# A change to a kernel

A Trainium2 kernel in Tile for eight cores. Each change is traced through the code before it is run; then its result is given, and at the end why.

## The inputs

From the reference program:

~~~python
D_MODEL = 1024
BATCH = 1
SEQ = 1024
DEPTH = 1
CHUNK = 64
N_MEM = 256
EPS = 1e-6
GLA_HEADS = 4
GLA_DK = 64
GLA_DV = 128
GLA_WIDTH = GLA_HEADS * GLA_DV
GLA_KW = GLA_HEADS * GLA_DK
GATE_RANK = 16
GATE_TAU = 16.0
SG_WIDTH = D_MODEL - GLA_WIDTH
SG_GROUPS = 4
SG_GROUP_CH = SG_WIDTH // SG_GROUPS
SG_BLOCK = 128
X_HEADS = 4
X_HEAD_DIM = D_MODEL // X_HEADS
D_FF = -(-8 * D_MODEL // (3 * 256)) * 256
OFF_Q = 0
OFF_K = OFF_Q + GLA_KW
OFF_V = OFF_K + GLA_KW
OFF_G = OFF_V + GLA_WIDTH
OFF_A = OFF_G + GLA_WIDTH
OFF_U = OFF_A + GATE_RANK
OFF_SV = OFF_U + SG_WIDTH
D_IN = OFF_SV + SG_WIDTH
kernel_name = "hybrid_gla_gmlp_memxattn_sandwich"
_drawn_inputs = setup_float32
def setup_float32(seed: int = 0) -> dict:
    key = jax.random.key(0)
    ks = jax.random.split(key, 24)
    L = DEPTH
    def w(k, shape, fan_in):
        return jax.random.normal(k, shape, jnp.float32) * (fan_in ** -0.5)
    def gain(k, shape):
        return 1.0 + 0.02 * jax.random.normal(k, shape, jnp.float32)
    def small(k, shape):
        return 0.02 * jax.random.normal(k, shape, jnp.float32)
    return {
        "x": jax.random.normal(ks[0], (BATCH, SEQ, D_MODEL), jnp.float32),
        "mem": jax.random.normal(ks[1], (BATCH, N_MEM, D_MODEL), jnp.float32),
        "norm_mix_pre": gain(ks[2], (L, D_MODEL)),
        "w_in": w(ks[3], (L, D_MODEL, D_IN), D_MODEL),
        "w_gate_up": w(ks[4], (L, GATE_RANK, GLA_KW), GATE_RANK),
        "b_gate": 0.5 + 0.1 * jax.random.normal(ks[5], (L, GLA_KW), jnp.float32),
        "gla_onorm": gain(ks[6], (L, GLA_WIDTH)),
        "sg_ln_g": gain(ks[7], (L, SG_WIDTH)),
        "sg_ln_b": small(ks[8], (L, SG_WIDTH)),
        "w_spatial": 0.5 * w(ks[9], (L, SG_GROUPS, SG_BLOCK, SG_BLOCK), SG_BLOCK),
        "b_spatial": gain(ks[10], (L, SG_GROUPS, SG_BLOCK)),
        "w_out": w(ks[11], (L, GLA_WIDTH + SG_WIDTH, D_MODEL), GLA_WIDTH + SG_WIDTH),
        "norm_mix_post": gain(ks[12], (L, D_MODEL)),
        "norm_x_pre": gain(ks[13], (L, D_MODEL)),
        "norm_mem": gain(ks[14], (L, D_MODEL)),
        "w_xq": w(ks[15], (L, D_MODEL, D_MODEL), D_MODEL),
        "w_xkv": w(ks[16], (L, D_MODEL, 2 * D_MODEL), D_MODEL),
        "w_xo": w(ks[17], (L, D_MODEL, D_MODEL), D_MODEL),
        "norm_x_post": gain(ks[18], (L, D_MODEL)),
        "norm_ffn_pre": gain(ks[19], (L, D_MODEL)),
        "w_ffn_gu": w(ks[20], (L, D_MODEL, 2 * D_FF), D_MODEL),
        "w_ffn_down": w(ks[21], (L, D_FF, D_MODEL), D_FF),
        "norm_ffn_post": gain(ks[22], (L, D_MODEL)),
    }
def setup_float32(seed=0):
    import zlib
    import numpy as np
    out = dict(_drawn_inputs(seed))
    spreads = {}
    factors = {'gla_onorm': 5.458,
     'sg_ln_g': 8.0,
     'sg_ln_b': 8.0,
     'b_spatial': 5.197,
     'norm_mix_post': 3.613,
     'norm_x_pre': 4.205,
     'norm_mem': 2.992,
     'norm_x_post': 13.821,
     'norm_ffn_pre': 11.247,
     'norm_ffn_post': 22.961}
    for name, (base, spread) in spreads.items():
        noise = np.random.default_rng([zlib.crc32(name.encode()), seed]).standard_normal(out[name].shape)
        drawn = base * np.exp(spread * noise) if base else spread * noise
        out[name] = __import__('jax').numpy.asarray(drawn.astype(out[name].dtype))
    for name, factor in factors.items():
        out[name] = (out[name] * factor).astype(out[name].dtype)
    return out
def setup_inputs():
    return {k: jnp.asarray(v).astype(jnp.bfloat16) for k, v in setup_float32(0).items()}
~~~

## The kernel

This version passes the check below.

~~~python
import numpy as np
import concourse.bass as bass
from concourse import mybir
from concourse.libnrt import PhysicalAddress
from concourse.replica_groups import get_dma_mask_from_physical, logical_to_physical_core_id
BF = mybir.dt.bfloat16
F32 = mybir.dt.float32
F16 = mybir.dt.float16
AF = mybir.ActivationFunctionType
ALU = mybir.AluOpType
AX = mybir.AxisListType
ET = mybir.EngineType
ALL8 = ("core_a", "core_b", "hbm")
GROUPS = [list(range(8))]
EPS = 1e-6
FJ = 11
FF = FJ * 128
def input_shard_spec():
    return {
        "x": (None, ALL8, None),
        "w_ffn_down": (None, "hbm", None),
        "w_xkv": (None, None, ALL8),
    }
def _tables():
    t = np.arange(128)
    same = (t[:, None] // 64) == (t[None, :] // 64)
    mdec = (same & (t[:, None] > t[None, :])).astype(np.float32)
    ind = (t[:, None] // 64 == np.arange(2)[None, :]).astype(np.float32)
    cf = np.concatenate([mdec, ind], axis=1)
    ident = np.eye(128, dtype=np.float32)
    cb = ident
    rk = np.zeros((8, 128, 26), np.float32)
    for r in range(8):
        for j in range(8):
            rk[r, :, j] = 1.0 if (7 - j) < r else 0.0
        d = np.ones(8)
        d[0] = 0
        rk[r, :, 8:16] = d
        rk[r, :, 16:24] = d
        rk[r, :, 24] = 1.0 if r < 4 else 0.0
        rk[r, :, 25] = 1.0 if r >= 4 else 0.0
    return cf, cb, rk
def kernel(tc, ins, outs):
    nc = tc.nc
    cf_np, cb_np, rk_np = _tables()
    cf_d = nc.inline_tensor(cf_np, name="cf_tab")
    cb_d = nc.inline_tensor(cb_np.astype(mybir.dt.np(BF)), name="cb_tab")
    rk_d = nc.inline_tensor(rk_np, name="rk_tab")
    pid = nc.sync.partition_id()
    half = pid % 2
    with tc.sbuf_pool(name="sb", bufs=1) as sb, tc.psum_pool(name="pp", bufs=1) as pp:
        with tc.manual_schedule(engines={ET.PE, ET.Activation, ET.DVE, ET.SP, ET.Pool}):
            _body(tc, nc, ins, outs[0], sb, pp, pid, half, cf_d, cb_d, rk_d)
def _body(tc, nc, ins, out, sb, pp, pid, half, cf_d, cb_d, rk_d):
    DEP = mybir.DependencyInfo(mybir.DependencyClass.Sync, mybir.DependencyReason.DATA)
    hold = [None]
    def T(shape, dt, name, tag=None, bufs=1):
        if tag is None:
            return sb.tile(shape, dt, name=name)
        return sb.tile(shape, dt, name=name, tag=tag, bufs=bufs)
    def PS(name="ps"):
        return pp.tile([128, 512], F32, tag="ps", name=name, bufs=5)
    def PT(name="pt", dt=F16):
        return pp.tile([128, 4 if dt == F32 else 8, 128], dt, tag="pt", name=name, bufs=2)
    def ld(dst, src):
        i = nc.sync.dma_start(out=dst, in_=src)
        if hold[0] is not None:
            tc.add_manual_dep(i.ins, hold[0].ins.name, DEP, reason="pace")
            hold[0] = None
        return i
    def ldg(dst, src):
        return nc.gpsimd.dma_start(out=dst, in_=src)
    V, A, G, P = nc.vector, nc.scalar, nc.gpsimd, nc.tensor
    zt = T([128, 512], BF, "zt")
    V.memset(zt[:], 0.0)
    on128 = T([128, 128], F16, "on128")
    V.memset(on128[:], 1.0)
    ones = T([1, 128], BF, "ones")
    V.memset(ones[:], 1.0)
    idle = pp.tile([128, 512], F32, tag="idle", name="idle", bufs=1)
    def warm(n):
        for _ in range(n):
            P.matmul(idle[:], zt[:, 0:128], zt[:], start=True, stop=True)
    st8 = T([128, 8, 260], F16, "st8")
    kv8 = T([128, 8, 512], F16, "kv8")
    cm1 = tc.collective(replica_groups=GROUPS, shared_outs=[st8[:], kv8[:]], sems=2)
    c1 = cm1.__enter__()
    x_t = T([128, 1024], BF, "x_t")
    idh = T([128, 128], F16, "idh")
    r0 = T([8, 128], BF, "r0")
    cb = T([128, 128], BF, "cb")
    cf = T([128, 130], F32, "cf")
    rk = T([128, 26], F32, "rk")
    rows = T([32, 128], BF, "rows")
    ld(x_t[:], ins["x"][0])
    ld(cb[:], cb_d[:, :])
    ld(r0[:], ins["norm_mix_pre"][0].rearrange("(a b) -> a b", b=128))
    winv = ins["w_in"][0].rearrange("(kt p) c -> p kt c", p=128)
    A0 = T([128, 2, 8, 512], BF, "A0", "A0", 1)
    A1 = T([128, 8192], BF, "A1", "A1", 1)
    A2 = T([128, 6144], BF, "A2", "A2", 1)
    def wload(t, c0, c1_):
        ld(t, winv[:, :, c0:c1_])
        return t
    def part(t, o, w):
        return t[:, o:o + 8 * w].rearrange("p (k c) -> p k c", k=8)
    w_a = wload(part(A2, 0, 256), 1536, 1792)
    w_gup = T([16, 256], BF, "w_gup")
    ld(w_gup[:], ins["w_gate_up"][0])
    grow = T([1, 768], BF, "grow")
    gro2 = A2[0:1, 4224:5760]
    ld(grow[:, 0:256], ins["b_gate"][0:1, :])
    ld(cf[:], cf_d[:, :])
    w_k = wload(part(A1, 0, 256), 256, 512)
    w_v = wload(A0[:, 0], 512, 1024)
    for i, (nm, n) in enumerate((("norm_x_pre", 8), ("norm_mem", 8), ("norm_ffn_pre", 8), ("gla_onorm", 4))):
        ldg(rows[8 * i:8 * i + n, :], ins[nm][0].rearrange("(a b) -> a b", b=128))
    ldg(rows[28:32, :], ins["b_spatial"][0])
    ldg(gro2[:, 0:512], ins["sg_ln_g"][0:1, :])
    ldg(gro2[:, 512:1024], ins["sg_ln_b"][0:1, :])
    ldg(gro2[:, 1024:1536], ins["norm_mix_post"][0:1, 0:512])
    ldg(grow[:, 256:768], ins["norm_mix_post"][0:1, 512:1024])
    ld(rk[:], rk_d[bass.ds(pid, 1), :, :].rearrange("o p f -> (o p) f"))
    mem = T([128, 2, 1024], BF, "mem", "m4", 3)
    ld(mem[:], ins["mem"][0].rearrange("(t p) d -> p t d", p=128))
    w_kv = T([128, 8, 256], BF, "w_kv")
    ld(w_kv[:], ins["w_xkv"][0].rearrange("(kt p) c -> p kt c", p=128))
    w_q = wload(part(A1, 2048, 256), 0, 256)
    w_g = A0[:, 1]
    wload(w_g[:, :, 0:256], 1024, 1280)
    ident = cb[:, 0:128]
    mdec = cf[:, 0:128]
    cind = cf[:, 128:130]
    mhalf = T([128, 4], F32, "mhalf")
    V.memset(mhalf[:], -0.5)
    B = T([128, 2, 8], F32, "B")
    V.memset(B[:], 0.0)
    junk = T([128, 1024], BF, "junk")
    A.preload_act_table_set("natural_log_exp_and_others")
    epst = T([128, 2], F32, "epst")
    V.memset(epst[:, 0:1], EPS)
    V.memset(epst[:, 1:2], 256.0 * EPS)
    def rstd(ss, name, scale, eps, w=1, on_pool=True):
        m = T([128, w], F32, name + "_m")
        (G if on_pool else V).tensor_scalar(m[:], ss, scale, eps, ALU.mult, ALU.add)
        r = T([128, w], F32, name + "_r")
        G.tensor_tensor(r[:], m[:], mhalf[:, 0:w], op=ALU.pow)
        return r
    logs = {}
    def rstd_a(ss, name, scale, bias, w=1, shift=0.0):
        m = T([128, w], F32, name + "_m")
        A.activation(m[:], ss, AF.Ln, bias=bias, scale=scale)
        r = T([128, w], F32, name + "_r")
        A.activation(r[:], m[:], AF.Exp, bias=shift, scale=-0.5)
        logs[name] = m
        return r
    V.tensor_copy(idh[:], ident)
    ssx = T([128, 1], F32, "ssx")
    A.activation(junk[:], x_t[:], AF.Square, accum_out=ssx[:])
    rx = rstd_a(ssx[:], "x", 1.0 / 1024, epst[:, 0:1])
    xn = T([128, 1024], F16, "xn", "t1", 1)
    V.tensor_scalar_mul(xn[:], x_t[:], rx[:])
    gcol0 = T([128, 8], F32, "gcol0")
    gps0 = PT("gps0", BF)
    warm(5)
    P.transpose(gps0[:, 0, 0:8], r0[:], ident[0:8, 0:8])
    warm(4)
    A.activation(gcol0[:], gps0[:, 0, 0:8], AF.Copy)
    gcol = T([128, 32], F32, "gcol")
    def bc(g, n, w=128):
        return g.unsqueeze(2).to_broadcast([128, n, w])
    def transpose_scaled(src, gap, dst, name, split=2):
        n = 8 // split
        for hh in range(split):
            p = PT(name)
            for k in range(n):
                kk = hh * n + k
                P.transpose(p[:, k, :], src[:, kk * 128:kk * 128 + 128], idh[:])
            V.tensor_tensor(dst[:, hh * n:hh * n + n, :], p[:, 0:n, :], bc(gap[:, hh * n:hh * n + n], n), op=ALU.mult)
    xT = T([128, 8, 128], F16, "xT", "xT", 3)
    transpose_scaled(xn, gcol0, xT, "xTp")
    warm(2)
    pa = PS("pa")
    for k in range(8):
        P.matmul(pa[0:16, 0:128], w_a[:, k, 0:16], xT[:, k, :], start=(k == 0), stop=(k == 7))
    alrT = T([16, 128], F16, "alrT")
    V.tensor_copy(alrT[:], pa[0:16, 0:128])
    warm(2)
    pz = PS("pz")
    P.matmul(pz[:, 0:256], ones[:], grow[:, 0:256], start=True, stop=False)
    P.matmul(pz[:, 0:256], alrT[:], w_gup[:], start=False, stop=True)
    pk = PS("pk")
    for k in range(8):
        P.matmul(pk[:, 0:256], xT[:, k, :], w_k[:, k, :], start=(k == 0), stop=(k == 7))
    az = T([128, 256], F32, "az")
    A.activation(az[:], pz[:, 0:256], AF.Abs)
    ez = T([128, 256], F32, "ez")
    A.activation(ez[:], az[:], AF.Exp, scale=-1.0)
    lz = T([128, 256], F32, "lz")
    A.activation(lz[:], ez[:], AF.Ln, bias=1.0)
    la = T([128, 256], F32, "la")
    V.scalar_tensor_tensor(la[:], pz[:, 0:256], 0.0, lz[:], ALU.min, ALU.subtract)
    pv = [PS("pv0"), PS("pv1")]
    for k in range(4):
        P.matmul(pv[0][:, 0:256], xT[:, k, :], w_v[:, k, 0:256], start=(k == 0), stop=False)
    gps = PT("gps", BF)
    P.transpose(gps[:, 0, 0:32], rows[:], ident[0:32, 0:32])
    V.tensor_copy(gcol[:], gps[:, 0, 0:32])
    pd = PS("pd")
    P.matmul(pd[:, 0:256], mdec, la[:], start=True, stop=True)
    for p in range(2):
        P.matmul(pd[:, 256 + 2 * p:258 + 2 * p], la[:, 128 * p:128 * p + 128], cind, start=True, stop=True)
    dec = T([128, 256], F32, "dec")
    A.activation(dec[:], pd[:, 0:256], AF.Exp, scale=1.0 / 16)
    kd = T([128, 256], F16, "kd")
    V.tensor_tensor(kd[:], pk[:, 0:256], dec[:], op=ALU.mult)
    ssm = T([128, 2], F32, "ssm")
    ac = T([128, 2, 2], F32, "ac")
    A.activation(ac[:].rearrange("p a b -> p (a b)"), pd[:, 256:260], AF.Exp, scale=1.0 / 16)
    A.activation(junk[:], mem[:, 0, :], AF.Square, accum_out=ssm[:, 0:1])
    st = T([128, 260], F16, "st")
    lat = T([128, 2, 2], F32, "lat")
    V.tensor_copy(lat[:].rearrange("p a b -> p (a b)"), pd[:, 256:260])
    lt = T([128, 2], F32, "lt")
    V.tensor_tensor(lt[:], lat[:, :, 0], lat[:, :, 1], op=ALU.add)
    V.tensor_copy(st[:, 256:258], lt[:])
    V.tensor_tensor(st[:, 258:260], lt[:], st[:, 256:258], op=ALU.subtract)
    atot = T([128, 2], F32, "atot")
    A.activation(atot[:], lt[:], AF.Exp, scale=1.0 / 16)
    for k in range(4, 8):
        P.matmul(pv[0][:, 0:256], xT[:, k, :], w_v[:, k, 0:256], start=False, stop=(k == 7))
    for k in range(8):
        P.matmul(pv[1][:, 0:256], xT[:, k, :], w_v[:, k, 256:512], start=(k == 0), stop=(k == 7))
    v = T([128, 512], F16, "v")
    A.activation(v[:, 0:256], pv[0][:, 0:256], AF.Copy)
    V.tensor_copy(v[:, 256:512], pv[1][:, 0:256])
    pu = [PS("pu0"), PS("pu1")]
    for c in range(2):
        for h in range(4):
            p, hh = h // 2, h % 2
            P.matmul(pu[c][64 * hh:64 * hh + 64, 128 * p:128 * p + 128],
                     kd[64 * c:64 * c + 64, 64 * h:64 * h + 64],
                     v[64 * c:64 * c + 64, 128 * h:128 * h + 128], start=True, stop=True)
    u0 = T([128, 256], F32, "u0")
    A.activation(u0[:], pu[0][:, 0:256], AF.Copy)
    A.activation(junk[:], mem[:, 1, :], AF.Square, accum_out=ssm[:, 1:2])
    for p in range(2):
        s = slice(128 * p, 128 * p + 128)
        last = V.scalar_tensor_tensor(st[:, s], u0[:, s], ac[:, p, 1:2], pu[1][:, s], ALU.mult, ALU.add)
    wkg = T([128, 8, 256], F16, "wkg")
    G.tensor_tensor(wkg[:, 0:4], w_kv[:, 0:4], bc(gcol[:, 8:12], 4, 256), op=ALU.mult)
    inc = c1.remote_dma_broadcast_einops(st8[:], st[:], remote_sem=c1.sems[0], repeat="R p f -> S p R f")
    c1.wait_inc(c1.sems[0], inc, acquire=[st8[:]])
    def bload(nm, n):
        t = T([128, n], BF, "b_" + nm)
        ld(t[:], ins[nm][0].partition_broadcast(128))
        return t
    def big(name, src, tag=None, bufs=1):
        vv = src.rearrange("(kt p) c -> p kt c", p=128)
        t = T([128, 2, 8, 512], BF, name, tag, bufs)
        for j in range(2):
            ld(t[:, j], vv[:, :, j * 512:(j + 1) * 512])
        return [t[:, 0], t[:, 1]]
    hold[0] = last
    w_sv = wload(part(A1, 4096, 512), 2064, 2576)
    wload(w_g[:, :, 256:512], 1280, 1536)
    ws = T([128, 4, 128], BF, "ws")
    ld(ws[:].rearrange("p q j -> p (q j)"), ins["w_spatial"][0].rearrange("g i j -> (g i j)").rearrange("(p c) -> p c", p=128))
    w_u1 = wload(part(A2, 2048, 272), 1792, 2064)
    w_o = big("w_o", ins["w_out"][0], "wo", 1)
    xqv = ins["w_xq"][0].rearrange("(kt p) c -> p kt c", p=128)
    w_xq = T([128, 2, 8, 512], BF, "w_xq", "xq", 1)
    for hb in range(2):
        ld(w_xq[:, hb], xqv[:, :, 512 * hb:512 * hb + 512])
    G.tensor_tensor(wkg[:, 4:8], w_kv[:, 4:8], bc(gcol[:, 12:16], 4, 256), op=ALU.mult)
    rm = rstd_a(ssm[:], "mem", 1.0 / 1024, epst[:, 0:1], w=2)
    memn = T([128, 2, 1024], F16, "memn", "m4", 3)
    memT = T([128, 8, 256], F16, "memT", "m4", 3)
    for t in range(2):
        V.tensor_scalar_mul(memn[:, t, :], mem[:, t, :], rm[:, t:t + 1])
    isc = T([128, 1], F32, "isc")
    V.reciprocal(isc[:], rx[:])
    V.tensor_scalar_add(isc[:], isc[:], 1.0)
    lnisc = T([128, 1], F32, "lnisc")
    A.activation(lnisc[:], isc[:], AF.Ln)
    pq = PS("pq")
    for p in range(2):
        for k in range(8):
            P.matmul(pq[:, 128 * p:128 * p + 128], w_q[:, k, 128 * p:128 * p + 128], xT[:, k, :], start=(k == 0), stop=(k == 7))
    def spread(dst, row):
        P.matmul(idle[:], ones[:], row, start=True, stop=True)
        return lambda e: e.activation(dst, idle[:], AF.Copy) if e is A else e.tensor_copy(dst, idle[:])
    lngb = T([128, 2, 512], BF, "lngb")
    gpm = T([128, 1024], BF, "gpm")
    mps = []
    for t in range(2):
        p = PT("memp")
        for k in range(8):
            P.transpose(p[:, k, :], memn[:, t, 128 * k:128 * k + 128], idh[:])
        mps.append(p)
    A.activation(memT[:, :, 0:128], mps[0][:], AF.Copy)
    A.activation(memT[:, :, 128:256], mps[1][:], AF.Copy)
    scl = T([128, 1], F32, "scl")
    V.reciprocal(scl[:], isc[:])
    qT = T([128, 2, 128], F16, "qT")
    V.tensor_copy(qT[:].rearrange("p a b -> p (a b)"), pq[:, 0:256])
    isc2 = T([128, 1], F32, "isc2")
    V.scalar_tensor_tensor(isc2[:], isc[:], 1.0 / 1024, isc[:], ALU.mult, ALU.mult)
    sx4 = T([128, 4], F32, "sx4")
    G.memset(sx4[:, 1:4], 0.0)
    V.scalar_tensor_tensor(sx4[:, 0:1], ssx[:], scl[:], scl[:], ALU.mult, ALU.mult)
    xs = T([128, 1024], F16, "xs")
    V.tensor_scalar_mul(xs[:], x_t[:], scl[:])
    lnscl = T([128, 1], F32, "lnscl")
    V.tensor_scalar_mul(lnscl[:], lnisc[:], -1.0)
    lnisc16 = T([128, 1], F32, "lnisc16")
    V.tensor_scalar_add(lnisc16[:], lnisc[:], -float(np.log(16.0)))
    spread(lngb[:, 0], gro2[:, 0:512])(V)
    pg = PS("pg")
    for k in range(8):
        P.matmul(pg[:, 0:256], xT[:, k, :], w_g[:, k, 0:256], start=(k == 0), stop=(k == 7))
    sp1 = spread(lngb[:, 1], gro2[:, 512:1024])
    pkk = PS("pkk")
    for t in range(2):
        for k in range(8):
            P.matmul(pkk[:, 256 * t:256 * t + 256], wkg[:, k, 128 * t:128 * t + 128], memT[:, k, :], start=(k == 0), stop=(k == 7))
    pu2 = PT("pu2", F32)[:].rearrange("p a b -> p (a b)")
    for k in range(8):
        P.matmul(pu2[:, 0:240], xT[:, k, :], w_a[:, k, 16:256], start=(k == 0), stop=(k == 7))
    kva = T([128, 512], F32, "kva")
    pkv = PS("pkv")
    def vcols(t):
        for k in range(8):
            P.matmul(pkv[:, 256 * t:256 * t + 256], memT[:, k, 128 * t:128 * t + 128], wkg[:, k, :], start=(k == 0), stop=(k == 7))
    lav = T([128, 8, 2], F32, "lav")
    V.tensor_tensor(lav[:], st8[:, :, 256:258], st8[:, :, 258:260], op=ALU.add)
    for p in range(2):
        V.tensor_tensor(B[:, p, 1:8], lav[:, 7:0:-1, p], rk[:, 0:7], op=ALU.mult)
    E = T([128, 16], F32, "E")
    V.tensor_tensor_scan(E[:], rk[:, 8:24], B[:].rearrange("p a b -> p (a b)"), 0.0, ALU.mult, ALU.add)
    W = T([128, 2, 8], F32, "W")
    A.activation(W[:].rearrange("p a b -> p (a b)"), E[:], AF.Exp, scale=1.0 / 16)
    A.preload_act_table_set("gelu_apprx_tanh_and_others")
    sp1(A)
    for p in range(2):
        V.tensor_tensor(W[:, p, :], W[:, p, :], rk[:, 0:8], op=ALU.mult)
    us = T([128, 7, 256], F16, "us", "us", 1)
    for j in range(7):
        for p in range(2):
            s = slice(128 * p, 128 * p + 128)
            (V if j < 6 else G).tensor_scalar_mul(us[:, j, s], st8[:, j, s], W[:, p, 7 - j:8 - j])
    psv = PS("psv")
    for k in range(8):
        P.matmul(psv[:], xT[:, k, :], w_sv[:, k, :], start=(k == 0), stop=(k == 7))
    sv = T([128, 512], F32, "sv", "t1", 1)
    A.activation(sv[:], psv[:], AF.Gelu_apprx_tanh)
    bs = T([128, 6], F32, "bs")
    V.bn_stats(bs[:], sv[:])
    ba = T([128, 2], F32, "ba")
    V.bn_aggr(ba[:], bs[:])
    rsv = rstd(ba[:, 1:2], "sv", 1.0, EPS)
    psin = PS("psin")
    for i, j in enumerate(range(7)):
        P.matmul(psin[:, 0:256], idh[:], us[:, j, :], start=(i == 0), stop=(i == 6))
    S = [T([128, 256], F16, "S0"), T([128, 256], F16, "S1")]
    for c in range(2):
        for p in range(2):
            s = slice(128 * p, 128 * p + 128)
            V.scalar_tensor_tensor(S[c][:, s], psin[:, s], ac[:, p, 0:1] if c == 0 else atot[:, p:p + 1],
                                   u0[:, s] if c == 0 else st[:, s], ALU.mult, ALU.add)
    nb = T([128, 1], F32, "nb")
    V.scalar_tensor_tensor(nb[:], ba[:, 0:1], -1.0, rsv[:], ALU.mult, ALU.mult)
    for k in range(8):
        P.matmul(pg[:, 256:512], xT[:, k, :], w_g[:, k, 256:512], start=(k == 0), stop=(k == 7))
    th = T([128, 512], F16, "th")
    A.activation(th[:], pg[:], AF.Tanh, scale=0.5)
    gs = T([128, 512], F16, "gs")
    pw = PT("pw", BF)
    for q in range(4):
        P.transpose(pw[:, q, :], ws[:, q, :], ident)
    wsT = T([128, 4, 32, 4], BF, "wsT")
    A.activation(wsT[:].rearrange("j g m q -> j q g m"), pw[:, 0:4, :].rearrange("j q (g m) -> j q g m", g=4), AF.Copy)
    G.memset(wsT[64:128, :, 0:16, :], 0.0)
    po = [PS("po0"), PS("po1")]
    for c in range(2):
        for h in range(4):
            p, hh = h // 2, h % 2
            P.matmul(po[hh][64 * c:64 * c + 64, 128 * p:128 * p + 128],
                     qT[64 * hh:64 * hh + 64, p, 64 * c:64 * c + 64],
                     S[c][64 * hh:64 * hh + 64, 128 * p:128 * p + 128], start=True, stop=True)
    svn = T([128, 512], F16, "svn")
    A.activation(svn[:], sv[:], AF.Identity, bias=nb[:], scale=rsv[:])
    sso = T([128, 4], F32, "sso")
    for h in range(4):
        p, hh = h // 2, h % 2
        A.activation(junk[:, 0:128], po[hh][:, 128 * p:128 * p + 128], AF.Square, accum_out=sso[:, h:h + 1])
    ro = rstd(sso[:], "o", 256.0 / (64.0 * 128.0), 256.0 * EPS, w=4)
    for k in range(8):
        P.matmul(pu2[:, 240:512], xT[:, k, :], w_u1[:, k, :], start=(k == 0), stop=(k == 7))
    ug = T([128, 512], F16, "ug")
    A.activation(ug[:], pu2, AF.Gelu_apprx_tanh)
    A.activation(kva[:], pkk[:], AF.Copy, scale=rk[:, 24:25])
    V.scalar_tensor_tensor(gs[:], th[:], 1.0, pg[:], ALU.add, ALU.mult)
    V.tensor_mul(svn[:], svn[:], lngb[:, 0])
    V.tensor_add(svn[:], svn[:], lngb[:, 1])
    spread(gpm[:, 0:512], gro2[:, 1024:1536])(A)
    vcols(0)
    mix = T([128, 1024], F16, "mix")
    mixT = T([128, 8, 128], F16, "mixT", "xT", 3)
    def gla(hs):
        for h in hs:
            p, hh = h // 2, h % 2
            V.scalar_tensor_tensor(mix[:, 128 * h:128 * h + 128], po[hh][:, 128 * p:128 * p + 128], ro[:, h:h + 1],
                                   gs[:, 128 * h:128 * h + 128], ALU.mult, ALU.mult)
    gla((0, 1))
    pzz = PS("pzz")
    for g in range(4):
        P.matmul(pzz[:, 128 * g:128 * g + 128], wsT[:, g].rearrange("j m q -> j (m q)"), svn[:, 128 * g:128 * g + 128], start=True, stop=True)
    vcols(1)
    for g in range(4):
        s = slice(128 * g, 128 * g + 128)
        V.scalar_tensor_tensor(mix[:, 512 + 128 * g:640 + 128 * g], pzz[:, s], gcol[:, 28 + g:29 + g], ug[:, s], ALU.add, ALU.mult)
    gla((2, 3))
    spread(gpm[:, 512:1024], grow[:, 256:768])(A)
    pm = PT("pm")
    for k in range(4, 8):
        P.transpose(pm[:, k, :], mix[:, 128 * k:128 * k + 128], idh[:])
    lasta = A.activation(mixT[:, 4:8, :], pm[:, 4:8, :], AF.Copy)
    pm2 = PT("pm2")
    for k in range(4):
        P.transpose(pm2[:, k, :], mix[:, 128 * k:128 * k + 128], idh[:])
    kv = T([128, 512], F16, "kv")
    lastkv = V.scalar_tensor_tensor(kv[:], pkv[:], rk[:, 25:26], kva[:], ALU.mult, ALU.add)
    V.tensor_tensor(mixT[:, 0:4, :], pm2[:, 0:4, :], bc(gcol[:, 24:28], 4), op=ALU.mult)
    inc = c1.remote_dma_broadcast_einops(kv8[:], kv[:], remote_sem=c1.sems[1], repeat="R p f -> S p R f")
    c1.wait_inc(c1.sems[1], inc, acquire=[kv8[:]])
    cm1.__exit__(None, None, None)
    A.preload_act_table_set("natural_log_exp_and_others")
    guv = ins["w_ffn_gu"][0].rearrange("(kt p) (s c) -> p kt s c", p=128, s=2)
    w_gu = []
    def guload(c, o, w):
        if o == 0:
            w_gu.append(T([128, 2, 8, 512 if c < 2 else 384], BF, f"w_gu{c}", f"A{c}", 1))
        for s in range(2):
            ld(w_gu[c][:, s, :, o:o + w], guv[:, :, s, bass.ds(half * FF + 512 * c + o, w)])
    cuts = ((0, 256), (256, 256), (512, 384), (896, 128))
    def proj(lhs, w, order):
        ps = []
        for a, n in cuts:
            p = PS("pj")
            for i, k in enumerate(order):
                P.matmul(p[:, 0:n], lhs[:, k, :], w[a // 512][:, k, a % 512:a % 512 + n], start=(i == 0), stop=(i == 7))
            ps.append(p)
        return ps
    class Norm:
        def __init__(self, ps, gb, base, sbase, name):
            self.base, self.sbase, self.name = base, sbase, name
            self.ss = T([128, 4], F32, name + "_ss")
            self.b = T([128, 4], F32, name + "_b")
            self.t = T([128, 1024], F16, name + "_t", "t1", 1)
            self.stt = T([128, 4], F32, name + "_stt")
            self.sxt = T([128, 4], F32, name + "_sxt")
            for i, (a, n) in enumerate(cuts):
                s = slice(a, a + n)
                A.activation(junk[:, s], ps[i][:, 0:n], AF.Square, accum_out=self.ss[:, i:i + 1])
                if i < 3:
                    G.tensor_scalar(self.b[:, i:i + 1], self.ss[:, i:i + 1], 1.0 / 1024, self.b[:, i - 1:i] if i else EPS, ALU.mult, ALU.add)
                V.tensor_mul(self.t[:, s], ps[i][:, 0:n], gb[:, s])
                if i < 2:
                    self.cross(i)
                    self.square(i)
            self.r = rstd_a(self.ss[:, 3:4], name, 1.0 / 1024, self.b[:, 2:3], shift=lnscl[:])
        def cross(self, i):
            s = slice(cuts[i][0], cuts[i][0] + cuts[i][1])
            V.scalar_tensor_tensor(mix[:, s], self.t[:, s], 2.0, self.base[:, s], ALU.mult, ALU.mult, accum_out=self.sxt[:, i:i + 1])
        def square(self, i):
            s = slice(cuts[i][0], cuts[i][0] + cuts[i][1])
            A.activation(junk[:, s], self.t[:, s], AF.Square, accum_out=self.stt[:, i:i + 1])
        def flip(self, pre, gap, dst):
            d = T([128, 128], F16, self.name + "_d")
            V.tensor_scalar_mul(d[:], idh[:], self.r[:])
            for hh in range(2):
                for k in range(4):
                    kk = 4 * hh + k
                    P.matmul(pre[hh][:, 128 * k:128 * k + 128], self.t[:, kk * 128:kk * 128 + 128], d[:], start=False, stop=(k == 3))
            self.cross(3)
            self.square(3)
            self.cross(2)
            self.square(2)
            V.tensor_tensor(dst[:, 0:4, :], pre[0][:].rearrange("p (a b) -> p a b", b=128), bc(gap[:, 0:4], 4), op=ALU.mult)
            for k in range(4):
                i = A.activation(dst[:, 4 + k, :], pre[1][:, 128 * k:128 * k + 128], AF.Copy, scale=gap[:, 4 + k:5 + k])
            self.sq = T([128, 5], F32, self.name + "_sq")
            V.scalar_tensor_tensor(self.sq[:, 0:4], self.stt[:], self.r[:], self.sxt[:], ALU.mult, ALU.add)
            V.scalar_tensor_tensor(self.sq[:, 0:4], self.sq[:, 0:4], self.r[:], self.sbase[:], ALU.mult, ALU.add, accum_out=self.sq[:, 4:5])
            return i
    def base_T(base, name):
        pre = []
        for hh in range(2):
            p = PS(name)
            for k in range(4):
                kk = 4 * hh + k
                P.matmul(p[:, 128 * k:128 * k + 128], base[:, kk * 128:kk * 128 + 128], idh[:], start=(k == 0), stop=False)
            pre.append(p)
        return pre
    pj = proj(mixT, w_o, (4, 5, 6, 7, 0, 1, 2, 3))
    x1p = base_T(xs, "x1p")
    warm(3)
    n1 = Norm(pj, gpm, xs, sx4, "x1")
    x1T = T([128, 8, 128], F16, "x1T", "xT", 3)
    n1.flip(x1p, gcol[:, 0:8], x1T)
    s16 = rstd_a(n1.sq[:, 4:5], "x1y", isc2[:], epst[:, 0:1], shift=lnisc16[:])
    ys = T([128, 1024], F16, "ys")
    sy4 = T([128, 4], F32, "sy4")
    G.memset(sy4[:, 1:4], 0.0)
    V.tensor_copy(sy4[:, 0:1], n1.sq[:, 4:5])
    for n in range(2):
        s = slice(512 * n, 512 * n + 512)
        G.tensor_scalar_mul(ys[:, s], n1.t[:, s], n1.r[:])
        G.tensor_add(ys[:, s], ys[:, s], xs[:, s])
    hold[0] = lastkv
    w_xo = big("w_xo", ins["w_xo"][0], "wo", 1)
    gpx = bload("norm_x_post", 1024)
    guload(0, 0, 256)
    guload(0, 256, 256)
    ns16 = T([128, 1], F32, "ns16")
    xqT = T([128, 8, 128], F16, "xqT")
    def xq_mm(h, p, khs):
        for kh in khs:
            for j in range(2):
                for k in range(4 * kh, 4 * kh + 4):
                    P.matmul(p[:, 128 * j:128 * j + 128], w_xq[:, h // 2, k, 256 * (h % 2) + 128 * j:256 * (h % 2) + 128 * j + 128], x1T[:, k, :], start=(k == 0 and j == 0), stop=(k == 7 and j == 1))
    def xq_out(h, p, e):
        dst, src = xqT[:, 2 * h:2 * h + 2, :], p[:, 0:256].rearrange("p (a b) -> p a b", b=128)
        if e is A:
            A.activation(dst, src, AF.Copy)
        else:
            V.tensor_copy(dst, src)
    mx = T([128, 4], F32, "mx")
    nm = T([128, 4], F32, "nm")
    sm = T([128, 4], F32, "sm")
    pe = T([128, 4, 256], F16, "pe")
    pscs = {}
    def scores(h):
        p = pscs[h] = PS("psc")
        for d in range(2):
            P.matmul(p[:, 0:256], xqT[:, 2 * h + d, :], kv8[:, h, 256 * d:256 * d + 256], start=(d == 0), stop=(d == 1))
    def top(h):
        V.reduce_max(mx[:, h:h + 1], pscs[h][:, 0:256], axis=AX.X)
        V.tensor_scalar_mul(nm[:, h:h + 1], mx[:, h:h + 1], ns16[:])
    def expo(h):
        A.activation(pe[:, h, :], pscs[h][:, 0:256], AF.Exp, bias=nm[:, h:h + 1], scale=s16[:], accum_out=sm[:, h:h + 1])
    oT = T([128, 8, 128], F16, "oT", "xT", 3)
    rs = T([128, 4], F32, "rs")
    pn = T([128, 4, 256], F16, "pn")
    pT = T([128, 4, 2, 128], F16, "pT")
    ppts = {}
    def norm_p(h):
        V.reciprocal(rs[:, h:h + 1], sm[:, h:h + 1])
        V.tensor_scalar_mul(pn[:, h, :], pe[:, h, :], rs[:, h:h + 1])
    def flip(h):
        ppts[h] = PT("ppT")
        for t in range(2):
            P.transpose(ppts[h][:, t, :], pn[:, h, 128 * t:128 * t + 128], idh[:])
    def take(h):
        V.tensor_copy(pT[:, h], ppts[h][:, 0:2, :])
    def pv_(h, pot=None):
        pot = pot or PS("pot")
        for d in range(2):
            for t in range(2):
                P.matmul(pot[:, 128 * d:128 * d + 128], kv8[:, 4 + h, 256 * t + 128 * d:256 * t + 128 * d + 128], pT[:, h, t, :], start=(t == 0), stop=(t == 1))
        pots[h] = pot
    def out_(h):
        A.activation(oT[:, 2 * h:2 * h + 2, :], pots[h][:, 0:256].rearrange("p (a b) -> p a b", b=128), AF.Copy)
    pots = {}
    p0, p1 = PS("pxq"), PS("pxq")
    for kh in range(2):
        xq_mm(0, p0, (kh,))
        xq_mm(1, p1, (kh,))
    xq_out(0, p0, V)
    xq_out(1, p1, V)
    p2 = PS("pxq")
    xq_mm(2, p2, (0,))
    scores(0)
    V.tensor_scalar_mul(ns16[:], s16[:], -1.0)
    top(0)
    xq_mm(2, p2, (1,))
    xq_out(2, p2, A)
    expo(0)
    scores(1)
    top(1)
    p3 = PS("pxq")
    xq_mm(3, p3, (0,))
    scores(2)
    norm_p(0)
    expo(1)
    xq_mm(3, p3, (1,))
    x38 = T([128, 4, 7, 256], BF, "x38", "xq", 1)
    xz = G.memset(x38[:].rearrange("p a b c -> p (a b c)").bitcast(F32), 0.0)
    xp = T([128, 8, 128], F16, "xp")
    rv = T([128, 1024], BF, "rv", "m4", 3)
    qp = T([128, 128], F16, "qp")
    cm2 = tc.collective(replica_groups=GROUPS, shared_outs=[xp[:], rv[:], x38[:], qp[:]], sems=7)
    c2 = cm2.__enter__()
    hold[0] = xz
    guload(1, 0, 512)
    xq_out(3, p3, A)
    top(2)
    flip(0)
    take(0)
    norm_p(1)
    expo(2)
    flip(1)
    pv_(0)
    scores(3)
    take(1)
    out_(0)
    top(3)
    pv_(1)
    norm_p(2)
    flip(2)
    take(2)
    expo(3)
    out_(1)
    pv_(2)
    norm_p(3)
    out_(2)
    flip(3)
    take(3)
    pj = []
    def xo(i, ks):
        a, n = cuts[i]
        for k in ks:
            P.matmul(pj[i][:, 0:n], oT[:, k, :], w_xo[a // 512][:, k, a % 512:a % 512 + n], start=(k == 0), stop=(k == 7))
    pot3 = PS("pot")
    pj += [PS("pj") for _ in cuts]
    xo(0, range(6))
    pv_(3, pot3)
    out_(3)
    xo(1, range(6))
    xo(0, (6, 7))
    xo(1, (6, 7))
    xo(2, range(8))
    xo(3, range(8))
    x2p = base_T(ys, "x2p")
    warm(3)
    n2 = Norm(pj, gpx, ys, sy4, "x2")
    x2T = T([128, 8, 128], F16, "x2T", "xT", 3)
    hold[0] = n2.flip(x2p, gcol[:, 16:24], x2T)
    q2 = rstd_a(n2.sq[:, 4:5], "x2y", isc2[:], epst[:, 0:1], shift=lnisc[:])
    A.preload_act_table_set("silu_and_others")
    def target(arm, rank):
        lg = arm.logical - arm.logical % 8 + rank
        ph = logical_to_physical_core_id(lg, arm.node_id_4)
        pa = PhysicalAddress.from_phys(ph, node_id=arm.node_id_4)
        return dict(pid=pa.pnc, routing_id=pa.rid, dma_engine_mask=get_dma_mask_from_physical(arm.pa.phys, ph))
    def engines_in(arm, q):
        lg = arm.logical - arm.logical % 8
        a, b = (logical_to_physical_core_id(lg + i, arm.node_id_4) for i in (q, 0))
        return get_dma_mask_from_physical(a, b).bit_count()
    def swap(dst, src, sem):
        for arm in tc.SwitchCoreId([ET.Pool], n=512):
            to = target(arm, (arm.logical % 8) ^ 1)
            c2.remote_dma(dst, src, remote_sem=sem, **to)
            c2.wait_inc(sem, to["dma_engine_mask"].bit_count(), acquire=[dst])
    swap(xp[:].rearrange("p a b -> p (a b)"), x2T[:].rearrange("p a b -> p (a b)"), c2.sems[0])
    guload(2, 0, 384)
    dq = T([128, 128], F16, "dq")
    V.tensor_scalar_mul(dq[:], idh[:], q2[:])
    qb = T([128, 128], F16, "qb")
    hO = T([128, FJ, 128], BF, "hO")
    hQ = T([128, FJ, 128], BF, "hQ")
    def gu_mm(src, j0, nj, mid=None):
        pgu = PS("pgu")
        w = 128 * nj
        for kh in range(2):
            if kh and mid:
                mid()
            for s in range(2):
                for j in range(j0, j0 + nj):
                    c, o = j // 4, 128 * (j % 4)
                    a = w * s + 128 * (j - j0)
                    for k in range(4 * kh, 4 * kh + 4):
                        P.matmul(pgu[:, a:a + 128], w_gu[c][:, s, k, o:o + 128], src[:, k, :], start=(k == 0 and a == 0), stop=(k == 7 and a == 2 * w - 128))
        return pgu
    def gu_act(pgu, q, dst, j0, nj):
        w = 128 * nj
        hs = T([128, 2, 128], F16, "hs", "hs", 2)
        V.tensor_tensor(hs[:, 0:nj, :], pgu[:, 0:w].rearrange("p (a b) -> p a b", b=128), q[:].unsqueeze(1).to_broadcast([128, nj, 128]), op=ALU.mult)
        sg = T([128, 256], BF, "sg", "sg", 3)
        i = A.activation(sg[:, 0:w], hs[:, 0:nj, :].rearrange("p a b -> p (a b)"), AF.Silu)
        V.tensor_mul(dst[:, j0:j0 + nj, :].rearrange("p a b -> p (a b)"), sg[:, 0:w], pgu[:, w:2 * w])
        return i
    def gu(src, q, dst, j0, nj):
        gu_act(gu_mm(src, j0, nj), q, dst, j0, nj)
    def scales():
        pqb = PT("pqb", F32)
        P.matmul(pqb[:, 0, :], on128[:], dq[:], start=True, stop=True)
        V.tensor_copy(qb[:], pqb[:, 0, :])
        swap(qp[:], qb[:], c2.sems[6])
    p0 = gu_mm(x2T, 0, 2)
    p1 = gu_mm(x2T, 2, 2, scales)
    hold[0] = gu_act(p0, qb, hO, 0, 2)
    gu_act(p1, qb, hO, 2, 2)
    w_dn = T([128, FJ, 1024], BF, "w_dn")
    for a, b in ((0, 4), (4, 8), (8, 11)):
        ld(w_dn[:, a:b, :], ins["w_ffn_down"][0][128 * a:128 * b, :].rearrange("(kt p) c -> p kt c", p=128))
    gpf = bload("norm_ffn_post", 1024)
    q2m = logs["x2y"]
    x2 = T([128, 1024], BF, "x2")
    x2s = T([128, 1024], F16, "x2s", "xT", 3)
    V.scalar_tensor_tensor(x2s[:], n2.t[:], n2.r[:], ys[:], ALU.mult, ALU.add)
    lnq = T([128, 1], F32, "lnq")
    V.tensor_scalar(lnq[:], q2m[:], -0.5, lnisc[:], ALU.mult, ALU.add)
    qq = T([128, 1], F32, "qq")
    V.scalar_tensor_tensor(qq[:], q2[:], 1.0 / 1024, q2[:], ALU.mult, ALU.mult)
    V.tensor_scalar_mul(x2[:], x2s[:], isc[:])
    for j in (0, 2, 4, 6, 8):
        gu(xp, qp, hQ, j, 2)
    gu(xp, qp, hQ, 10, 1)
    gu(x2T, qb, hO, 4, 2)
    fp = T([128, 1024], BF, "fp", "m4", 3)
    for n in range(2):
        pf = PS("pf")
        for j in range(FJ):
            P.matmul(pf[:], hQ[:, j, :], w_dn[:, j, 512 * n:512 * n + 512], start=(j == 0), stop=(j == FJ - 1))
        if n == 0:
            A.activation(fp[:, 0:512], pf[:], AF.Copy)
        else:
            V.tensor_copy(fp[:, 512:1024], pf[:])
    swap(rv[:], fp[:], c2.sems[1])
    gu(x2T, qb, hO, 6, 2)
    gu(x2T, qb, hO, 8, 2)
    gu(x2T, qb, hO, 10, 1)
    A.preload_act_table_set("natural_log_exp_and_others")
    t3 = T([128, 1024], BF, "t3", "m4", 3)
    ssf = T([128, 3], F32, "ssf")
    bf_ = T([128, 2], F32, "bf")
    for i, (a, n) in enumerate(((0, 512), (512, 256), (768, 256))):
        s = slice(a, a + n)
        pf = PS("pf")
        P.matmul(pf[:, 0:n], ident, rv[:, s], start=True, stop=False)
        for j in range(FJ):
            P.matmul(pf[:, 0:n], hO[:, j, :], w_dn[:, j, s], start=False, stop=(j == FJ - 1))
        A.activation(junk[:, s], pf[:, 0:n], AF.Square, accum_out=ssf[:, i:i + 1])
        if i < 2:
            G.tensor_scalar(bf_[:, i:i + 1], ssf[:, i:i + 1], qq[:], bf_[:, 0:1] if i else EPS, ALU.mult, ALU.add)
        V.tensor_mul(t3[:, s], pf[:, 0:n], gpf[:, s])
    rf = rstd_a(ssf[:, 2:3], "f", qq[:], bf_[:, 1:2], shift=lnq[:])
    x3 = T([128, 1024], BF, "x3", "t1", 1)
    ov = out[0].rearrange("(r p) f -> p r f", p=128)
    for c in range(4):
        s = slice(256 * c, 256 * c + 256)
        V.scalar_tensor_tensor(x3[:, s], t3[:, s], rf[:], x2[:, s], ALU.mult, ALU.add)
    for arm in tc.SwitchCoreId([ET.Pool], n=512):
        r = arm.logical % 8
        for c in range(4 if r else 0):
            c2.remote_dma(x38[:, c, r - 1, :], x3[:, 256 * c:256 * c + 256], remote_sem=c2.sems[2 + c], **target(arm, 0))
    for c in range(4):
        for arm in tc.SwitchCoreId([ET.Pool], n=512):
            if arm.logical % 8 == 0:
                c2.wait_inc(c2.sems[2 + c], sum(engines_in(arm, q) for q in range(1, 8)), acquire=[x38[:, c]])
    ld(ov[:, 0, 0:512], x3[:, 0:512])
    ld(ov[:, 0, 512:1024], x3[:, 512:1024])
    for c in range(4):
        ld(ov[:, 1:8, 256 * c:256 * c + 256], x38[:, c])
    cm2.__exit__(None, None, None)
~~~

## The check

Each version is built for the chip and then run in the instruction-level simulator with its race detector on. The run must end, and the outputs must be finite and agree with the reference within bounds. A version can fail by a data race, a semaphore race, a deadlock, NaN or inf, wrong values, a read of memory that it has not written, or a refusal by the build. The simulator fills memory that was never written with NaN and refuses most reads of bytes that still belong to an earlier tile. Tile gives a tile its slot at its first write; tiles of one tag take their slots in the order in which the code first writes them, while other ready work may be reordered; a deadlock over slots is found when the kernel is built. The race detector takes semaphore waits and drains, with what follows from them, as order. Queue order serves between TensorE's matmuls and transposes, except in the row-tile case below; on another engine it does not order a compute instruction's write after an earlier compute instruction's read, whatever the distance. It also counts as data races, when nothing orders them, two engines on one PSUM bank and 32-partition quadrant, reads included; two matmuls from different row tiles of one tiling mode into one bank and quadrant; and two Pool instructions in which different Q7 cores both read or both write the same 16 partitions, the cores being counted from each operand's start partition. A wait on an engine's compute instruction covers its earlier compute instructions. Most reads of SBUF or PSUM bytes last written under another tensor's name are refused, padding included.

## Change 1, to the kernel above

~~~diff
--- before.py
+++ after.py
@@ -321,17 +321,16 @@
         P.matmul(pg[:, 0:256], xT[:, k, :], w_g[:, k, 0:256], start=(k == 0), stop=(k == 7))
     sp1 = spread(lngb[:, 1], gro2[:, 512:1024])
     pkk = PS("pkk")
-    for t in range(2):
+    def kcols(t):
         for k in range(8):
             P.matmul(pkk[:, 256 * t:256 * t + 256], wkg[:, k, 128 * t:128 * t + 128], memT[:, k, :], start=(k == 0), stop=(k == 7))
     pu2 = PT("pu2", F32)[:].rearrange("p a b -> p (a b)")
-    for k in range(8):
-        P.matmul(pu2[:, 0:240], xT[:, k, :], w_a[:, k, 16:256], start=(k == 0), stop=(k == 7))
+    def ucols(ks):
+        for k in ks:
+            P.matmul(pu2[:, 0:240], xT[:, k, :], w_a[:, k, 16:256], start=(k == 0), stop=(k == 7))
+    kcols(0)
+    ucols(range(4))
     kva = T([128, 512], F32, "kva")
-    pkv = PS("pkv")
-    def vcols(t):
-        for k in range(8):
-            P.matmul(pkv[:, 256 * t:256 * t + 256], memT[:, k, 128 * t:128 * t + 128], wkg[:, k, :], start=(k == 0), stop=(k == 7))
     lav = T([128, 8, 2], F32, "lav")
     V.tensor_tensor(lav[:], st8[:, :, 256:258], st8[:, :, 258:260], op=ALU.add)
     for p in range(2):
@@ -372,24 +371,26 @@
     V.scalar_tensor_tensor(nb[:], ba[:, 0:1], -1.0, rsv[:], ALU.mult, ALU.mult)
     for k in range(8):
         P.matmul(pg[:, 256:512], xT[:, k, :], w_g[:, k, 256:512], start=(k == 0), stop=(k == 7))
+    ucols(range(4, 8))
     th = T([128, 512], F16, "th")
     A.activation(th[:], pg[:], AF.Tanh, scale=0.5)
     gs = T([128, 512], F16, "gs")
+    svn = T([128, 512], F16, "svn")
+    A.activation(svn[:], sv[:], AF.Identity, bias=nb[:], scale=rsv[:])
     pw = PT("pw", BF)
     for q in range(4):
         P.transpose(pw[:, q, :], ws[:, q, :], ident)
     wsT = T([128, 4, 32, 4], BF, "wsT")
     A.activation(wsT[:].rearrange("j g m q -> j q g m"), pw[:, 0:4, :].rearrange("j q (g m) -> j q g m", g=4), AF.Copy)
     G.memset(wsT[64:128, :, 0:16, :], 0.0)
-    po = [PS("po0"), PS("po1")]
+    po_ = PS("po")
+    po = [po_[:, 0:256], po_[:, 256:512]]
     for c in range(2):
         for h in range(4):
             p, hh = h // 2, h % 2
             P.matmul(po[hh][64 * c:64 * c + 64, 128 * p:128 * p + 128],
                      qT[64 * hh:64 * hh + 64, p, 64 * c:64 * c + 64],
                      S[c][64 * hh:64 * hh + 64, 128 * p:128 * p + 128], start=True, stop=True)
-    svn = T([128, 512], F16, "svn")
-    A.activation(svn[:], sv[:], AF.Identity, bias=nb[:], scale=rsv[:])
     sso = T([128, 4], F32, "sso")
     for h in range(4):
         p, hh = h // 2, h % 2
@@ -399,12 +400,9 @@
         P.matmul(pu2[:, 240:512], xT[:, k, :], w_u1[:, k, :], start=(k == 0), stop=(k == 7))
     ug = T([128, 512], F16, "ug")
     A.activation(ug[:], pu2, AF.Gelu_apprx_tanh)
-    A.activation(kva[:], pkk[:], AF.Copy, scale=rk[:, 24:25])
     V.scalar_tensor_tensor(gs[:], th[:], 1.0, pg[:], ALU.add, ALU.mult)
     V.tensor_mul(svn[:], svn[:], lngb[:, 0])
     V.tensor_add(svn[:], svn[:], lngb[:, 1])
-    spread(gpm[:, 0:512], gro2[:, 1024:1536])(A)
-    vcols(0)
     mix = T([128, 1024], F16, "mix")
     mixT = T([128, 8, 128], F16, "mixT", "xT", 3)
     def gla(hs):
@@ -412,29 +410,37 @@
             p, hh = h // 2, h % 2
             V.scalar_tensor_tensor(mix[:, 128 * h:128 * h + 128], po[hh][:, 128 * p:128 * p + 128], ro[:, h:h + 1],
                                    gs[:, 128 * h:128 * h + 128], ALU.mult, ALU.mult)
-    gla((0, 1))
     pzz = PS("pzz")
     for g in range(4):
         P.matmul(pzz[:, 128 * g:128 * g + 128], wsT[:, g].rearrange("j m q -> j (m q)"), svn[:, 128 * g:128 * g + 128], start=True, stop=True)
-    vcols(1)
+    kcols(1)
     for g in range(4):
         s = slice(128 * g, 128 * g + 128)
         V.scalar_tensor_tensor(mix[:, 512 + 128 * g:640 + 128 * g], pzz[:, s], gcol[:, 28 + g:29 + g], ug[:, s], ALU.add, ALU.mult)
-    gla((2, 3))
-    spread(gpm[:, 512:1024], grow[:, 256:768])(A)
+    gla(range(4))
+    sp2 = spread(gpm[:, 0:512], gro2[:, 1024:1536])
     pm = PT("pm")
     for k in range(4, 8):
         P.transpose(pm[:, k, :], mix[:, 128 * k:128 * k + 128], idh[:])
-    lasta = A.activation(mixT[:, 4:8, :], pm[:, 4:8, :], AF.Copy)
-    pm2 = PT("pm2")
+    A.activation(kva[:], pkk[:], AF.Copy, scale=rk[:, 24:25])
+    A.activation(mixT[:, 4:8, :], pm[:, 4:8, :], AF.Copy)
+    sp2(A)
+    sp3 = spread(gpm[:, 512:1024], grow[:, 256:768])
+    pkv = PT("pkv", F32)[:].rearrange("p a b -> p (a b)")
+    kv = T([128, 512], F16, "kv")
+    def vcols(t, ks):
+        for k in ks:
+            P.matmul(pkv[:, 256 * t:256 * t + 256], memT[:, k, 128 * t:128 * t + 128], wkg[:, k, :], start=(k == 0), stop=(k == 7))
+    def kv_out(t):
+        s = slice(256 * t, 256 * t + 256)
+        return V.scalar_tensor_tensor(kv[:, s], pkv[:, s], rk[:, 25:26], kva[:, s], ALU.mult, ALU.add)
+    vcols(0, range(8))
     for k in range(4):
-        P.transpose(pm2[:, k, :], mix[:, 128 * k:128 * k + 128], idh[:])
-    kv = T([128, 512], F16, "kv")
-    lastkv = V.scalar_tensor_tensor(kv[:], pkv[:], rk[:, 25:26], kva[:], ALU.mult, ALU.add)
-    V.tensor_tensor(mixT[:, 0:4, :], pm2[:, 0:4, :], bc(gcol[:, 24:28], 4), op=ALU.mult)
-    inc = c1.remote_dma_broadcast_einops(kv8[:], kv[:], remote_sem=c1.sems[1], repeat="R p f -> S p R f")
-    c1.wait_inc(c1.sems[1], inc, acquire=[kv8[:]])
-    cm1.__exit__(None, None, None)
+        P.transpose(pm[:, k, :], mix[:, 128 * k:128 * k + 128], idh[:])
+    V.tensor_tensor(mixT[:, 0:4, :], pm[:, 0:4, :], bc(gcol[:, 24:28], 4), op=ALU.mult)
+    kv_out(0)
+    sp3(A)
+    vcols(1, range(4))
     A.preload_act_table_set("natural_log_exp_and_others")
     guv = ins["w_ffn_gu"][0].rearrange("(kt p) (s c) -> p kt s c", p=128, s=2)
     w_gu = []
@@ -468,6 +474,7 @@
                 V.tensor_mul(self.t[:, s], ps[i][:, 0:n], gb[:, s])
                 if i < 2:
                     self.cross(i)
+                if i < 1:
                     self.square(i)
             self.r = rstd_a(self.ss[:, 3:4], name, 1.0 / 1024, self.b[:, 2:3], shift=lnscl[:])
         def cross(self, i):
@@ -476,7 +483,7 @@
         def square(self, i):
             s = slice(cuts[i][0], cuts[i][0] + cuts[i][1])
             A.activation(junk[:, s], self.t[:, s], AF.Square, accum_out=self.stt[:, i:i + 1])
-        def flip(self, pre, gap, dst):
+        def flip(self, pre, gap, dst, extra=None):
             d = T([128, 128], F16, self.name + "_d")
             V.tensor_scalar_mul(d[:], idh[:], self.r[:])
             for hh in range(2):
@@ -484,12 +491,17 @@
                     kk = 4 * hh + k
                     P.matmul(pre[hh][:, 128 * k:128 * k + 128], self.t[:, kk * 128:kk * 128 + 128], d[:], start=False, stop=(k == 3))
             self.cross(3)
+            self.square(1)
+            for hh in range(2):
+                k0 = 4 * hh
+                V.tensor_tensor(dst[:, k0:k0 + 2, :], pre[hh][:, 0:256].rearrange("p (a b) -> p a b", b=128), bc(gap[:, k0:k0 + 2], 2), op=ALU.mult)
+                for k in (2, 3):
+                    i = A.activation(dst[:, k0 + k, :], pre[hh][:, 128 * k:128 * k + 128], AF.Copy, scale=gap[:, k0 + k:k0 + k + 1])
+            if extra:
+                extra()
+            self.square(2)
             self.square(3)
             self.cross(2)
-            self.square(2)
-            V.tensor_tensor(dst[:, 0:4, :], pre[0][:].rearrange("p (a b) -> p a b", b=128), bc(gap[:, 0:4], 4), op=ALU.mult)
-            for k in range(4):
-                i = A.activation(dst[:, 4 + k, :], pre[1][:, 128 * k:128 * k + 128], AF.Copy, scale=gap[:, 4 + k:5 + k])
             self.sq = T([128, 5], F32, self.name + "_sq")
             V.scalar_tensor_tensor(self.sq[:, 0:4], self.stt[:], self.r[:], self.sxt[:], ALU.mult, ALU.add)
             V.scalar_tensor_tensor(self.sq[:, 0:4], self.sq[:, 0:4], self.r[:], self.sbase[:], ALU.mult, ALU.add, accum_out=self.sq[:, 4:5])
@@ -505,10 +517,15 @@
         return pre
     pj = proj(mixT, w_o, (4, 5, 6, 7, 0, 1, 2, 3))
     x1p = base_T(xs, "x1p")
-    warm(3)
+    vcols(1, range(4, 8))
+    warm(1)
     n1 = Norm(pj, gpm, xs, sx4, "x1")
     x1T = T([128, 8, 128], F16, "x1T", "xT", 3)
-    n1.flip(x1p, gcol[:, 0:8], x1T)
+    lasts = []
+    n1.flip(x1p, gcol[:, 0:8], x1T, lambda: lasts.append(kv_out(1)))
+    inc = c1.remote_dma_broadcast_einops(kv8[:], kv[:], remote_sem=c1.sems[1], repeat="R p f -> S p R f")
+    c1.wait_inc(c1.sems[1], inc, acquire=[kv8[:]])
+    cm1.__exit__(None, None, None)
     s16 = rstd_a(n1.sq[:, 4:5], "x1y", isc2[:], epst[:, 0:1], shift=lnisc16[:])
     ys = T([128, 1024], F16, "ys")
     sy4 = T([128, 4], F32, "sy4")
@@ -518,7 +535,7 @@
         s = slice(512 * n, 512 * n + 512)
         G.tensor_scalar_mul(ys[:, s], n1.t[:, s], n1.r[:])
         G.tensor_add(ys[:, s], ys[:, s], xs[:, s])
-    hold[0] = lastkv
+    hold[0] = lasts[0]
     w_xo = big("w_xo", ins["w_xo"][0], "wo", 1)
     gpx = bload("norm_x_post", 1024)
     guload(0, 0, 256)
@@ -608,40 +625,30 @@
     top(2)
     flip(0)
     take(0)
+    scores(3)
     norm_p(1)
     expo(2)
+    pv_(0)
     flip(1)
-    pv_(0)
-    scores(3)
-    take(1)
     out_(0)
     top(3)
+    take(1)
     pv_(1)
     norm_p(2)
     flip(2)
-    take(2)
     expo(3)
     out_(1)
+    take(2)
+    warm(1)
     pv_(2)
     norm_p(3)
     out_(2)
     flip(3)
     take(3)
-    pj = []
-    def xo(i, ks):
-        a, n = cuts[i]
-        for k in ks:
-            P.matmul(pj[i][:, 0:n], oT[:, k, :], w_xo[a // 512][:, k, a % 512:a % 512 + n], start=(k == 0), stop=(k == 7))
-    pot3 = PS("pot")
-    pj += [PS("pj") for _ in cuts]
-    xo(0, range(6))
-    pv_(3, pot3)
+    warm(1)
+    pv_(3)
     out_(3)
-    xo(1, range(6))
-    xo(0, (6, 7))
-    xo(1, (6, 7))
-    xo(2, range(8))
-    xo(3, range(8))
+    pj = proj(oT, w_xo, range(8))
     x2p = base_T(ys, "x2p")
     warm(3)
     n2 = Norm(pj, gpx, ys, sy4, "x2")
~~~

### Trace

1. Hunks in order.
- `kcols(t)` and `ucols(ks)` split the `pkk` and `pu2` groups. `kcols(0)` and `ucols(range(4))` run early, and `pkv` with its `vcols` leaves the "ps" tag here.
- `ucols(range(4, 8))` follows the second half of `pg`, and the `svn` activation moves ahead of `pw`.
- `po0` and `po1` become two halves of one tile, `po_`.
- `kva`, the gpm spreads and `vcols(0)` leave their old place. `kcols(1)` follows `pzz`, and `gla` runs once over four heads.
- `sp2` and `sp3` are split spreads. `pm2` goes, so `pm` is written twice. `pkv` becomes a "pt" tile, `kv` is written in two halves, and the broadcast and the exit of `cm1` move later.
- `Norm`: `square(1)` moves into `flip`, each `pre` bank is drained by both V and A, and `extra` is a new hook.
- `vcols(1, range(4, 8))` follows `base_T`. `kv_out(1)` runs through `extra`, and `hold` takes `lasts[0]`.
- Attention is reordered, and the split `xo` becomes `proj(oT, w_xo, range(8))`.

2. `pkk`: can the late second group spoil the first? `kcols(0)` ends with stop at k=7 on columns 0:256. `kcols(1)` opens with start at k=0 on columns 256:512 of the same bank. The Trainium skill's PSUM page says that a first matmul clears the written-bits of the bank and not its data. Group 0 has nothing more to add, so its columns stay. `kva` reads all 512 columns after both groups. Sound.

3. `pu2`: is anything started in its bank while the group on 0:240 is open? k=0..3 run early and k=4..7 after `pg`. Between them PE writes `psv`, `psin` and `pg`, all "ps" tiles. The start on 240:512 comes after k=7, so the group closes first.

4. "pt" slots (2): `mps[0]`, `mps[1]`, `pu2`, `pw`, `pm`, `pkv`, then the `ppT` tiles.
- `pm` takes the slot of `pu2`, released by the `ug` activation.
- `pkv` takes the other slot; both slots are released by reads on A, the `ug` activation and the `wsT` copy.
- `ppT` 0 takes the slot of `pm`, released by the V multiply into `mixT[:, 0:4]`.
- `ppT` 1 takes that of `pkv`, released by `kv_out(1)` inside `n1.flip`.
Each release is queued on A or V and does not need the waiting PE write. No cycle. The F32 form is 4·128·4 = 2048 bytes, one bank.

5. "ps" slots (5): in first-write order `pg`, `pkk`, `psv`, `psin`, `po`, `pzz`, `pj` ×4, `x1p` ×2. When `pzz` is first written, `psv` is already drained by A, and `pg` is drained by `gs` on V, which does not need `pzz`. `pj` 0 can need the slot of `pkk`, whose last reader `kva` waits only for `kcols(1)`, earlier on PE. The second `x1p` is a sixth tile among five slots. It waits for the `Norm` reads of `pj` 0 on A and V, and those wait for no later PE work. No deadlock shows.

6. Spread bank `idle`: can a matmul overwrite it before its reader? `sp2` matmul, `sp2(A)`, `sp3` matmul, `sp3(A)`, then `warm(1)` after `base_T`. Between each matmul and its copy no `warm` or `spread` stands in the code. The copies fill both halves of `gpm` before `V.tensor_mul(self.t[:, s], ps[i][:, 0:n], gb[:, s])`.

7. `po_`: which row tiles write it? The lines are

`po = [po_[:, 0:256], po_[:, 256:512]]`
`P.matmul(po[hh][64 * c:64 * c + 64, 128 * p:128 * p + 128], qT[64 * hh:64 * hh + 64, p, ...], S[c][64 * hh:64 * hh + 64, ...], start=True, stop=True)`

By hand for c=0:
- h=0: p=0, hh=0. The operands start at partition 0, so the row tile is rows 0–63. The output is partitions 0–63, columns 0:128 of `po_`.
- h=1: p=0, hh=1. The operands start at partition 64, so the row tile is rows 64–127. The output is partitions 0–63, columns 256:384 of `po_`.
- h=2: hh=0, rows 0–63, output columns 128:256.
- h=3: hh=1, rows 64–127, output columns 384:512.
For c=1, h=3 the output moves to partitions 64–127, with the same alternation of row tiles.

Contraction 64 and 64 output rows is one tiling mode throughout. So h=0 and h=1 are consecutive matmuls from different row tiles into the same bank and the same quadrants 0 and 1.

8. Does anything order them? Before the change `po[hh]` was a separate "ps" tile for each hh, so each row tile had its own bank. Now `po_` is [128, 512] F32, 2048 bytes a partition, exactly one bank, so both halves share it. Disjoint columns do not help, since the conflict is by bank and quadrant. The Trainium skill's PSUM page says that two TensorE writes from different row tiles of one tiling mode into one bank and quadrant raise the collision, and that software must keep them apart. Between two TensorE instructions Tile supplies queue order only, and the check excludes queue order across row tiles. No semaphore wait or drain stands between h=0 and h=1. This is a data race on every schedule.

9. For comparison, `pu[c]` takes its operands at `64 * c` and its bank by c, so there each row tile still has its own bank. The fault is particular to `po_`.

10. `pkv`: `kv_out(0)` reads columns 0:256 on V before `vcols(1, range(4))` writes the same bank. The code order makes PE wait, as Tile serializes two engines on one bank of a tile. `vcols(1)` closes after `base_T`, with only other banks written in between, and `kv_out(1)` follows.

11. `pm` twice: the second transposes wait for the `mixT[:, 4:8]` copy on A. Each pair of 2-byte elements fills an aligned word. Fine.

12. `flip`: V and then A read one `pre` bank. They fall under the same serialization. All four `stt` and `sxt` columns are written before `self.sq`.

13. Broadcast: both halves of `kv` are written before it, and `lasts[0]` exists because `extra()` runs in `n1.flip`. `scores` reads `kv8` after the wait. The waiting engine is not printed. The Pool work that `n1.r` needs is queued before the wait, so no cycle shows.

14. Attention: PE runs flip 0, scores 3, pv 0, flip 1, pv 1, flip 2, pv 2, flip 3, pv 3. `scores(3)` needs `xq_out(3)`, earlier on A. `expo(3)` needs `top(3)`, which needs `scores(3)`. `proj` follows `out_(3)`. No cycle.

15. Weighing: slots, groups, spreads and the moved collective close. The one fault is step 7, certain on every schedule, with nothing earlier that stops the build or the run. The forecast is that the race detector will report two matmuls of different row tiles in the bank of `po_`.

Verdict before the run: it fails with a data race (chance of passing: 4 in 100).

### Result

The version failed with a data race.

~~~text
concourse.bass_interp.WorkerRaceCondition: Worker process crashed during simulation: 1 (exit code 1), 3 (exit code 1), 4 (exit code 1), 5 (exit code 1), 6 (exit code 1), 7 (exit code 1), 8 (exit code 1)
Worker 1 raised bass_rust.PsumBankConflict: PSUM bank conflict (core 0): PE WRITE(po_490) and the earlier PE WRITE(po_490) both use PSUM bank 5, partitions 0-31, and nothing orders them: the earlier instruction is PE instruction #305 and engine PE is only synchronized with PE instructions through #271. PSUM collision: two Tensor Engine matmuls from different row tiles (stationary operands at SBUF partitions 0 and 64, tiling mode 64x64) write the same PSUM bank quadrant (partitions 0-63 and 0-63) without ordering. The PE array runs different row tiles of one tiling mode concurrently; on trn2 th [cut]
Prior Instruction I-491 :  PE Matmult wait:S[DVE_88]>=55 out=[dt.float32@po_490_set:[[512, 64], [1, 128]]] in=[dt.float16@S0_457_set:[[256, 64], [1, 128]], dt.float16@qT_363_set:[[256, 64], [1, 64]]] start_tensor_calc=True stop_tensor_calc=True tile_size=(64, 64) tile_position=(0, 0) ldweights=False  layer=timed_kernel
Current Instruction I-492 :  PE Matmult out=[dt.float32@po_490_set+256:[[512, 64], [1, 128]]] in=[dt.float16@S0_457_set+16384:[[256, 64], [1, 128]], dt.float16@qT_363_set+16384:[[256, 64], [1, 64]]] start_tensor_calc=True stop_tensor_calc=True tile_size=(64, 64) tile_position=(64, 0) ldweights=False  layer=timed_kernel
Prior Instruction Traceback:
File "kernel.py", line 53, in kernel
_body(tc, nc, ins, outs[0], sb, pp, pid, half, cf_d, cb_d, rk_d)
File "kernel.py", line 391, in _body
P.matmul(po[hh][64 * c:64 * c + 64, 128 * p:128 * p + 128],
~~~

## Trying a fix

Step 7 of the trace found this: `I-491`, from partition 0, and `I-492`, from partition 64, write `po_490` in PSUM bank 5, partitions 0-31, unordered. Each `hh` needs its own bank again; only the `po_` lines are at fault, and `pu[c]` already splits its banks so.

~~~diff
--- before.py
+++ after.py
@@ -384,6 +384,5 @@
     A.activation(wsT[:].rearrange("j g m q -> j q g m"), pw[:, 0:4, :].rearrange("j q (g m) -> j q g m", g=4), AF.Copy)
     G.memset(wsT[64:128, :, 0:16, :], 0.0)
-    po_ = PS("po")
-    po = [po_[:, 0:256], po_[:, 256:512]]
+    po = [PS("po0"), PS("po1")]
     for c in range(2):
         for h in range(4):
~~~

Two live tiles never share a bank, so the row tiles no longer meet. The risk is one more "ps" tile while `pkk` stays open: `pg`, `pkk`, `po0`, `po1` and `pzz` are five tiles for five slots. `psv` and `psin` are drained by A and V without later PE work, so `po1` and `pzz` find slots. The later `pj` tiles wait only for reads that need earlier PE work. A fault hidden behind the race, in the moved broadcast or `flip`, remains the main doubt. Chance of passing: 87 in 100.

The patched version passed the check.

The run confirms that separate `po0` and `po1` tiles pass; no second fault showed. The try counts `pg` beside `pzz`, but the first `pzz` matmul waits for `svn`, which V finishes after `gs`, the last reader of `pg`. So at most `pkk`, `po0`, `po1` and `pzz` are in use together there. The patched version was not run on a chip. The patch cures the fault and adds no order between the row tiles. It gives up only the shared `po_` bank, so a "ps" slot; the other hunks stay, though no run tested one alone. No other place to mend shows.

## Why change 1 failed

The deciding rule is in the check and on the Trainium skill's PSUM page: matmuls from different row tiles of one tiling mode may not write one bank and quadrant unordered, whatever their columns. Before the change, a tile for each `hh` gave each row tile a bank.

The hazard is real on a chip: that page reports error 1004 measured on trn2 at four or more fp32 columns per matmul, and here there are 128.

The trace in hindsight. Steps 7 and 8 decided it.

Step 13 says "The waiting engine is not printed". By default `wait_inc` itself executes nothing and holds no engine; later accesses to `kv8` wait.

Step 4's "`pm` takes the slot of `pu2`" is a guess: either "pt" slot may be free by then, and no printed line fixes the choice.

Step 5 weighs one `po` tile. The patched version has two, and its slot order neither deadlocks in the build nor stops the run.

To carry over. When a change merges two PSUM tiles into one bank, list the start partitions of the matmul operands that write each half: within one tiling mode, operands at 0 and 64 as here are different row tiles, and queue order alone does not separate their writes to one bank and quadrant.
